# A change to a kernel

A Trainium2 kernel in raw Bass. Each change is traced through the code before it is run; then its result is given, and at the end why.

## The inputs

From the reference program:

~~~python
D_MODEL = 1024
BATCH = 1
SEQ = 1024
DEPTH = 2
N_HEADS_A = 8
HEAD_DIM_A = 64
ROPE_DIM_A = HEAD_DIM_A // 4
DILATED_BRANCHES = ((128, 1), (512, 4), (2048, 16))
MLA_HEADS = 8
MLA_NOPE = 64
MLA_ROPE = 32
MLA_V = 64
MLA_Q_RANK = 256
MLA_KV_RANK = 128
ROPE_THETA = 500000.0
Q_BLOCK = 128
MIX_A = N_HEADS_A * HEAD_DIM_A
MIX_B = MLA_HEADS * MLA_V
ATTN_IN = 3 * MIX_A + MLA_Q_RANK + MLA_KV_RANK + MLA_ROPE
D_INNER = 2 * D_MODEL
SSD_HEADDIM = 64
SSD_HEADS = D_INNER // SSD_HEADDIM
SSD_GROUPS = 4
D_STATE = 128
D_CONV = 4
CHUNK = 256
XBC_DIM = D_INNER + 2 * SSD_GROUPS * D_STATE
SSD_IN = D_INNER + XBC_DIM + SSD_HEADS
N_GROUPS = 4
EXPERTS_PER_GROUP = 8
N_EXPERTS = N_GROUPS * EXPERTS_PER_GROUP
TOP_K_IN_GROUP = 2
D_EXPERT = 512
MOE_BLOCK = 128
NORM_EPS = 1e-6
kernel_name = 'hybrid_dilated_mla_ssd_hmoe'
~~~

The reference program's inputs, by name, type and shape:

~~~text
x: float32 [1, 1024, 1024]
positions: int32 [1, 1024]
attn_norm: float32 [1, 1024]
w_in_attn: float32 [1, 1024, 1952]
mla_q_norm: float32 [1, 256]
w_uq: float32 [1, 256, 768]
mla_kv_norm: float32 [1, 128]
w_ukv: float32 [1, 128, 1024]
w_out_attn: float32 [1, 1024, 1024]
ssd_norm: float32 [1, 1024]
w_in_ssd: float32 [1, 1024, 5152]
conv_w: float32 [1, 4, 3072]
conv_b: float32 [1, 3072]
dt_bias: float32 [1, 32]
a_log: float32 [1, 32]
d_skip: float32 [1, 32]
gate_norm: float32 [1, 2048]
w_out_ssd: float32 [1, 2048, 1024]
moe_norm: float32 [2, 1024]
w_group: float32 [2, 1024, 4]
b_group: float32 [2, 4]
w_router: float32 [2, 1024, 32]
b_router: float32 [2, 32]
w_gate: float32 [2, 32, 1024, 512]
w_up: float32 [2, 32, 1024, 512]
w_down: float32 [2, 32, 512, 1024]
final_norm: float32 [1024]
~~~

## The kernel

This version passes the check below. Parts that the changes do not touch are left out, as marked.

~~~python
import math
from contextlib import ExitStack
import numpy as np
import concourse.bass as bass
from concourse import mybir
F32 = mybir.dt.float32
I32 = mybir.dt.int32
F32R = mybir.dt.float32r
ALU = mybir.AluOpType
ACT = mybir.ActivationFunctionType
AX = mybir.AxisListType
P = 128
D = 1024
S = 1024
NT = S // P
# ... lines 16 to 34 left out
NBLK = NE + 2 * S // P
# ... lines 36 to 51 left out
C_ID = 0
C_FREQ = C_ID + P
C_EARLY = C_FREQ + NFREQ
C_MASKA = C_EARLY
C_MASKB = C_MASKA + S
C_UPPER = C_MASKB + S
C_STRICT = C_UPPER + P
C_ONES = C_STRICT + P
C_IOTA = C_ONES + P
C_TOK = C_IOTA + P
C_DESC = C_TOK + 2 * NT
C_GDESC = C_DESC + EPG
C_BLK = C_GDESC + NG
NC_ = C_BLK + (NBLK - NE)
def constants():
    c = np.zeros((P, NC_), np.float32)
    c[:, C_ID:C_ID + P] = np.eye(P)
    q = np.arange(P)[:, None]
    dist = q + (S - P) - np.arange(S)[None, :]
    many = sum(((dist >= 0) & (dist <= w) & (dist % d == 0)).astype(np.float64) for w, d in BRANCHES)
    c[:, C_MASKA:C_MASKA + S] = np.where(many > 0, -np.log(np.maximum(many, 1)), -NEG)
    c[:, C_MASKB:C_MASKB + S] = np.where(dist >= 0, 0.0, -NEG)
    i = np.arange(P)[None, :]
    c[:, C_UPPER:C_UPPER + P] = q <= i
    c[:, C_STRICT:C_STRICT + P] = q < i
    c[:, C_ONES:C_ONES + P] = 1.0
    c[:, C_IOTA:C_IOTA + P] = i
    c[:, C_TOK:C_TOK + 2 * NT] = q + P * np.arange(2 * NT)[None, :] - NO_ROW
    def frequencies(rot):
        return (np.float32(THETA) ** (-np.arange(0, rot, 2, dtype=np.float32) / np.float32(rot))).astype(np.float32)
    c[:, C_FREQ:C_FREQ + NFREQ] = np.concatenate([s * frequencies(rot) for rot in (ROPE_A, ROPE_B) for s in (-1, 1)])
    c[:, C_DESC:C_DESC + EPG] = EPG - np.arange(EPG)
    c[:, C_GDESC:C_GDESC + NG] = NG - np.arange(NG)
    c[:, C_BLK:C_BLK + NBLK - NE] = np.arange(NBLK - NE)
    return c
PRIMED = 4
class Stage:
    spent = []
    def __init__(self, nc, name):
        self.nc, self.name, self.ctx, self.sems = nc, name, ExitStack(), []
    def __enter__(self):
        return self
    def sb(self, name, shape, dt=F32):
        return self.ctx.enter_context(self.nc.sbuf_tensor(f"{self.name}_{name}", shape, dt))
    def ps(self, name, shape, dt=F32):
        return self.ctx.enter_context(self.nc.psum_tensor(f"{self.name}_{name}", shape, dt))
    def sem(self, name):
        s = self.nc.alloc_semaphore(f"{self.name}_{name}")
        self.sems.append(s)
        return s
    def block(self, clear=True):
# ... lines 103 to 109 stand in the diff
            Stage.spent = Stage.spent + self.sems
class Names:
    pass
def bits(x):
    return x.bitcast(F32)
def split_product(nc, out, left, right, start, stop):
    (lh, ll), (rh, rl) = left, right
    nc.tensor.matmul(out, lh, rh, start=start, stop=False)
    nc.tensor.matmul(out, lh, rl, start=False, stop=False)
    return nc.tensor.matmul(out, ll, rh, start=False, stop=stop)
def keep_busy(nc, K, out, n):
    for _ in range(n):
        nc.tensor.transpose(out, K.ident, K.ident)
class Chain:
    def __init__(self, eng, sem, base=0):
        self.eng, self.sem, self.base, self.n = eng, sem, base, 0
    def __call__(self, ins):
        self.n += 1
        ins.then_inc(self.sem, 1)
        self.eng.wait_ge(self.sem, self.base + self.n)
LOW = QR + KVR + ROPE_B
BLOCKS = ((0, MIX_A), (MIX_A, MIX_A), (3 * MIX_A, LOW), (2 * MIX_A, MIX_A))
Q_BLK, K_BLK, L_BLK, V_BLK = range(4)
def project_stage(nc, K, A, F):
    UNITS = [(b, t) for b in range(len(BLOCKS)) for t in range(NT)]
    NU, NQK = len(UNITS), 2 * NT
    NW = ND * len(BLOCKS)
    RAW, RING, TOK, BANKS = 6, 9, 3, 3
    with Stage(nc, "proj") as st:
        HH, HL = (st.sb(n, [P, ND, S], F32R) for n in ("x_high", "x_low"))
        raw = [K.gain[:, j * HALF:(j + 1) * HALF] for j in range(2)] + [st.sb(f"raw{j}", [P, HALF]) for j in range(2, RAW)]
        wh, wl = ([st.sb(f"{n}{j}", [P, HALF], F32R) for j in range(RING)] for n in ("w_high", "w_low"))
        tok = [st.sb(f"tok{j}", [P, HA, DH]) for j in range(TOK)]
        cols = [st.sb(f"cols{a}", [P, HA // 2, P]) for a in range(2)]
        pos, posf = st.sb("pos", [NT, P], I32), st.sb("posf", [NT, P])
        ss, rstd = st.sb("ss", [P, NT]), st.sb("rstd", [P, NT])
        ss2, rstd2 = st.sb("ss2", [P, 2, NT]), st.sb("rstd2", [P, 2, NT])
        ta, tb = st.sb("rope_a", [P, HA, ROPE_A]), st.sb("rope_b", [P, HA, ROPE_A])
        kb = st.sb("rope_kb", [P, NT, ROPE_B])
        gains = st.sb("gain_rows", [2 * ND, P])
        junk2 = st.sb("junk2", [P, QR + KVR])
        ka = junk2[:, 0:NT * ROPE_B].rearrange("p (t n) -> p t n", n=ROPE_B)
        flat = F.low[:, :, :].rearrange("p t n -> p (t n)")
        junk, spare = flat[:, 2 * D:3 * D], st.sb("spare", [P, 1])
        ang, turns = (x[:, 0:NT * NFREQ].rearrange("p (t n) -> p t n", n=NFREQ) for x in (tok[1][:, :, :].rearrange("p h n -> p (h n)"), tok[2][:, :, :].rearrange("p h n -> p (h n)")))
        pm = [st.ps(f"pm{j}", [P, HALF]) for j in range(BANKS)]
        px = [st.ps(f"px{h}", [P, ND // 2, P]) for h in range(2)]
        pt = [st.ps(f"pt{a}", [P, HA // 2, P]) for a in range(2)]
        pp = st.ps("pp", [P, 4, P])
        consts_in, vecs_in, pos_in, rest_in, gains_out = (st.sem(n) for n in ("consts_in", "vecs_in", "pos_in", "rest_in", "gains_out"))
        x_loaded = [st.sem(f"x_loaded{t}") for t in range(NT)]
        raw_loaded = [st.sem(f"raw_loaded{j}") for j in range(RAW)]
        stored = [st.sem(f"stored{a}") for a in range(2)]
        pos_cast, pos_turned, angle, sine, gains_turned, gains_kept = (st.sem(n) for n in (
            "pos_cast", "pos_turned", "angle", "sine", "gains_turned", "gains_kept"))
        one, squares, mean, root, inverse, x_turned, x_high, x_low = (st.sem(n) for n in (
            "one", "squares", "mean", "root", "inverse", "x_turned", "x_high_ready", "x_low_ready"))
# ... lines 167 to 196 left out
        def _(sp):
# ... lines 198 to 205 left out
            def store(i):
# ... lines 207 to 209 left out
                sp.dma_start(dst[:, :, tile(t)], cols[i % 2][:, :, :]).then_inc(stored[i % 2], 16)
# ... lines 211 to 236 left out
            for a in range(2):
                sp.wait_ge(stored[a], 16 * (NQK // 2))
# ... lines 239 to 289 left out
        def _(act):
# ... lines 291 to 300 left out
            def take_root(t):
                act.wait_ge(mean, t + 1)
                nc.scalar.activation(rstd[:, t:t + 1], ss[:, t:t + 1], ACT.Sqrt).then_inc(root, 1)
# ... lines 304 to 327 left out
            nc.scalar.activation(spare[:, :], spare[:, :], ACT.Sqrt)
# ... lines 329 to 353 left out
        def _(dve):
# ... lines 355 to 360 left out
            def square(t):
# ... lines 362 to 366 left out
                V.tensor_scalar(ss[:, t:t + 1], ss[:, t:t + 1], 1.0 / D, EPS, ALU.mult, ALU.add).then_inc(mean, 1)
            def invert(t):
                dve.wait_ge(root, t + 1)
# ... lines 370 to 409 left out
            def keep(i):
                dve.wait_ge(turned, i + 1)
                if i >= 2:
                    dve.wait_ge(stored[i % 2], 16 * (i // 2))
# ... lines 414 to 442 left out
            V.memset(spare[:, :], 1.0).then_inc(one, 1)
# ... lines 444 to 617 left out
def attention_stage(nc, K, early_dma):
    PAIRS = (HA + HB) // 2
    STEPS = [(p, t) for p in range(PAIRS) for t in range(NT)]
    NS, RING, BANKS, EARLY = len(STEPS), 4, 2, HALF // P
    with Stage(nc, "att") as st:
        qk = [st.sb(f"qk{a}", [P, 4, S]) for a in range(2)]
        pr = [st.sb(f"pr{n}", [P, S]) for n in range(RING)]
# ... lines 625 to 627 left out
        sc = [st.ps(f"sc{a}", [P, S]) for a in range(2)]
# ... lines 629 to 737 left out
        def _(dve):
            def mask(s, a):
# ... lines 740 to 747 left out
                nc.vector.tensor_tensor_reduce(pr[n % RING][:, 0:w], sc[a][:, 0:w], m[:, S - w:S], 1.0, -NEG, ALU.add, ALU.min,
# ... lines 749 to 811 left out
def out_stage(nc, K, A):
    with Stage(nc, "out") as st:
        wh, wl = (st.sb(n, [P, ND, D], F32R) for n in ("w_high", "w_low"))
        oh, ol = ([st.sb(f"{n}{a}", [P, ND, P], F32R) for a in range(2)] for n in ("o_high", "o_low"))
        py = [st.ps(f"py{a}", [P, D]) for a in range(2)]
        junk, spare = st.sb("junk", [P, D]), st.sb("spare", [P, 1])
# ... lines 818 to 821 left out
        mean, root, rstd_ok = (st.sem(n) for n in ("mean", "root", "rstd_ready"))
# ... lines 823 to 848 left out
        def _(act):
# ... lines 850 to 858 left out
            nc.scalar.activation(spare[:, :], K.ones[:, 0:1], ACT.Sqrt)
# ... lines 860 to 866 left out
            act.wait_ge(mean, 1)
            nc.scalar.activation(K.rstd[:, 0:NT - 1], K.rstd[:, 0:NT - 1], ACT.Sqrt).then_inc(root, 1)
            square(NT - 1)
        @block.vector
        def _(dve):
# ... lines 872 to 882 left out
            for t in range(NT):
# ... lines 884 to 888 left out
                if t == NT - 2:
                    dve.wait_ge(squares, NT - 1)
                    V.tensor_scalar(K.rstd[:, 0:NT - 1], K.ssq[:, 0:NT - 1], 1.0 / D, EPS, ALU.mult, ALU.add).then_inc(mean, 1)
                    dve.wait_ge(root, 1)
                    V.reciprocal(K.rstd[:, 0:NT - 1], K.rstd[:, 0:NT - 1]).then_inc(rstd_ok, 1)
                    dve.wait_ge(rstd_ok, 1)
# ... lines 895 to 899 left out
def attention_layer(nc, K, A):
    with Stage(nc, "attn_layer") as outer:
        ctx, K.wo_loaded = outer.ctx, outer.sem("wo_loaded")
        def sb(name, shape):
            return ctx.enter_context(nc.sbuf_tensor(name, shape, F32))
        K.first, K.first_in = [K.gain[:, n * HALF:(n + 1) * HALF] for n in range(2)], outer.sem("first_in")
        K.kr_stored = outer.sem("shared_stored")
        K.q_stored, K.k_stored = ([outer.sem(f"{n}_stored{a}") for a in range(2)] for n in "qk")
        with ExitStack() as early:
            def tmp(name, shape, dt=F32):
                return early.enter_context(nc.sbuf_tensor(name, shape, dt))
# ... lines 911 to 916 left out
        K.B2, K.B1 = (sb(n, [P, ND, S]) for n in ("B2", "B1"))
        K.B3 = K.X
# ... lines 919 to 924 left out
def ssd_project_stage(nc, K, A):
# ... lines 926 to 928 left out
    NTILES, RAW, PAR, BANKS, RING = len(TILES), 3, range(2), 4, 3
# ... lines 930 to 952 left out
    with Stage(nc, "sproj") as st:
        raw = [K.gain[:, :], st.sb("raw1", [P, D]), K.pre[:, 4 * S + 2 * (LEFT + S):5 * S + 2 * (LEFT + S)]]
        with ExitStack() as early:
            hn = [early.enter_context(nc.sbuf_tensor(f"sproj_hn{a}", [P, D], F32))[:, :] for a in PAR]
# ... lines 957 to 961 left out
        acc, c, u = ([K.pre[:, first + a * w:first + (a + 1) * w] for a in PAR] for first, w in ((0, S), (2 * S, S), (4 * S, LEFT + S)))
# ... lines 963 to 968 left out
        ss, rstd, spare = st.sb("ss", [P, NT]), st.sb("rstd", [P, NT]), st.sb("spare", [P, 1])
# ... lines 970 to 985 left out
        squares, mean, root, inverted, scaled, x_turned, x_high, x_low, gained = (st.sem(n) for n in (
            "squares", "mean", "root", "inverted", "scaled", "x_turned", "x_high", "x_low", "gained"))
# ... lines 988 to 1011 left out
        def _(sp):
# ... lines 1013 to 1016 left out
            def rows_of(t):
                for k in PAR:
                    if t >= RING:
                        sp.wait_ge(added[k], t - RING + 1)
                    r = k * S + t * P
# ... lines 1022 to 1119 left out
        def _(act):
# ... lines 1121 to 1161 left out
            def take_root(t):
                act.wait_ge(mean, t + 1)
                nc.scalar.activation(ss[:, t:t + 1], ss[:, t:t + 1], ACT.Sqrt).then_inc(root, 1)
# ... lines 1165 to 1172 left out
            nc.scalar.activation(spare[:, :], K.ones[:, 0:1], ACT.Sqrt)
# ... lines 1174 to 1242 left out
        def _(dve):
# ... lines 1244 to 1265 left out
            def convolve(i):
# ... lines 1267 to 1272 left out
                V.tensor_scalar(acc[a][:, :], u[a][:, 0:S], tap[:, t, 0:1], None, ALU.mult).then_inc(steps, 1)
                for n in range(1, CONV):
                    dve.wait_ge(steps, (CONV - 1) * i + n)
                    last = V.scalar_tensor_tensor(out=acc[a][:, :], in0=u[a][:, n:n + S], scalar=tap[:, t, n:n + 1], in1=acc[a][:, :],
# ... lines 1277 to 1319 left out
            def average(t):
                dve.wait_ge(squares, t + 1)
                V.tensor_scalar(ss[:, t:t + 1], ss[:, t:t + 1], 1.0 / D, EPS, ALU.mult, ALU.add).then_inc(mean, 1)
            def invert(t):
                dve.wait_ge(root, t + 1)
# ... lines 1325 to 1391 left out
def scan_stage(nc, K, A, early_dma):
    GW, KT = HG * HD, HG * HD // P
    ITEMS = [(g, c) for g in range(G) for c in range(NT)]
    NI, RING, LOAD = len(ITEMS), 4, 4
    with Stage(nc, "scan") as st:
# ... lines 1397 to 1408 left out
        px, py = ([st.ps(f"{n}{a}", [P, GW]) for a in PAR] for n in ("px", "py"))
# ... lines 1410 to 1472 left out
        def _(pe):
# ... lines 1474 to 1487 left out
            def back(n):
# ... lines 1489 to 1513 left out
            for n in range(NI):
                if n + 1 < NI:
                    front(n + 1)
                back(n)
# ... lines 1518 to 1558 left out
        def _(dve):
# ... lines 1560 to 1580 left out
            def back(n):
# ... lines 1582 to 1604 left out
            for n in range(NI):
                if n + 1 < NI:
                    front(n + 1)
                back(n)
# ... lines 1609 to 1638 left out
def ssd_out_stage(nc, K, A):
# ... lines 1640 to 1642 left out
    with Stage(nc, "sout") as st:
# ... lines 1644 to 1648 left out
        py = [st.ps(f"py{a}", [P, D]) for a in range(2)]
        junk = st.sb("junk", [P, D])
        mean, root, rstd_ok, scaled, turned, high_ok, low_ok, w_high, w_low, done, added, squares, gain_in = (st.sem(n) for n in (
            "mean", "root", "rstd_ready", "scaled", "turned", "high_ready", "low_ready", "w_high_ready", "w_low_ready",
# ... lines 1653 to 1667 left out
        def _(act):
# ... lines 1669 to 1674 left out
            act.wait_ge(mean, 1)
            nc.scalar.activation(K.ss[:, :, :], K.ss[:, :, :], ACT.Sqrt).then_inc(root, 1)
# ... lines 1677 to 1695 left out
            act.wait_ge(mean, 2)
            nc.scalar.activation(K.rstd[:, 0:NT - 1], K.rstd[:, 0:NT - 1], ACT.Sqrt).then_inc(root, 1)
            square(ITEMS - 1)
        @block.vector
        def _(dve):
# ... lines 1701 to 1712 left out
            V.tensor_scalar(K.ss[:, :, :], K.ss[:, :, :], 1.0 / (DI // G), EPS, ALU.mult, ALU.add).then_inc(mean, 1)
            dve.wait_ge(root, 1)
            V.reciprocal(K.ss[:, :, :], K.ss[:, :, :]).then_inc(rstd_ok, 1)
            dve.wait_ge(rstd_ok, 1)
# ... lines 1717 to 1737 left out
            V.tensor_scalar(K.rstd[:, 0:NT - 1], K.ssq[:, 0:NT - 1], 1.0 / D, EPS, ALU.mult, ALU.add).then_inc(mean, 1)
            dve.wait_ge(root, 2)
            V.reciprocal(K.rstd[:, 0:NT - 1], K.rstd[:, 0:NT - 1]).then_inc(rstd_ok, 1)
            dve.wait_ge(rstd_ok, 2)
# ... lines 1742 to 1778 left out
def ssd_layer(nc, K, A):
    with Stage(nc, "ssd_layer") as outer:
        ctx, K.wo_loaded = outer.ctx, outer.sem("wo_loaded")
        def sb(name, shape):
            return ctx.enter_context(nc.sbuf_tensor(name, shape, F32))
        K.heads, K.ss = sb("heads", [P, 7, NT, HS]), sb("gate_ss", [P, NT, G])
        W = HG * HALF
        X = HG * HD // P * HALF
        K.pre = sb("pre", [P, W + X + 2 * (HALF + CONV - 1)])
        K.sums = K.pre[:, 0:W].rearrange("p (h n) -> p h n", n=HALF)
        K.xT = K.pre[:, W:W + X].rearrange("p (k n) -> p k n", n=HALF)
        K.bT, K.cT = (K.pre[:, W + X + n * HALF:W + X + (n + 1) * HALF] for n in range(2))
        K.first_loaded, K.first_sums = outer.sem("first_loaded"), outer.sem("first_sums")
        def first_operands(sp):
            sp.dma_start(K.bT, K.XC[DI // P, :, 0:HALF]).then_inc(K.first_loaded, 16)
            sp.dma_start(K.cT, K.XC[DI // P + G, :, 0:HALF]).then_inc(K.first_loaded, 16)
            sp.dma_start(K.xT, K.XC[0:HG * HD // P, :, 0:HALF].rearrange("k p n -> p k n")).then_inc(K.first_loaded, 16)
            sp.dma_start(K.sums, K.CSR[0:HG, 0:HALF].partition_broadcast(P)).then_inc(K.first_sums, 16)
        K.first_operands = first_operands
        with ExitStack() as early:
            K.HH, K.HL = (early.enter_context(nc.sbuf_tensor(f"ssd_{n}", [P, ND, S], F32R)) for n in ("high", "low"))
            ssd_project_stage(nc, K, A)
        K.w_out = sb("w_out", [P, DI // P // 2, D])
        K.y_first = [sb(f"y_first{a}", [P, G // 2, DI // G]) for a in range(2)]
        K.y_loaded = [outer.sem(f"y_loaded{a}") for a in range(2)]
        def out_weights(sp, k):
            if k < DI // P // 2:
                sp.dma_start(K.w_out[:, k, :], A["w_out_ssd"][k * P:(k + 1) * P, :]).then_inc(K.wo_loaded, 16)
        scan_stage(nc, K, A, out_weights)
        ssd_out_stage(nc, K, A)
def plan_stage(nc, K, A, layer, M, first_weights):
    C, T2, RING, CH = K.consts, 2 * NT, 4, 2 * P
    PACK = 4096
    HALVES = P // 2 + NL
    with Stage(nc, f"plan{layer}") as st:
        wr = st.sb("wr", [P, ND, NL])
        rstd = K.rstd
        gf = K.gain
        hn = K.hn_first + [st.sb(f"hn{a}", [P, D])[:, :] for a in range(2, RING)]
        hT = [st.sb(f"hT{a}", [P, ND, CH]) for a in range(2)]
        lt, fold = st.sb("lt", [HALVES, S]), st.sb("fold", [HALVES, NL])
        L = st.sb("L", [P, NT, NL])
        gm, gv, m1, m2, ex, den, gden = (st.sb(n, [P, NT]) for n in ("gm", "gv", "m1", "m2", "ex", "den", "gden"))
        eden = [st.sb(f"eden{k}", [P, NT]) for k in range(2)]
        goh, gt = st.sb("goh", [P, NT, NG]), st.sb("gt", [P, NT, NG])
        pick = st.sb("pick", [P, NT, EPG, NG])
        ing, et = st.sb("ing", [P, NT, EPG]), st.sb("et", [P, NT, EPG])
        oh = [st.sb(f"oh{k}", [P, NT, EPG]) for k in range(2)]
        either = st.sb("either", [P, NT, EPG])
        choice = st.sb("choice", [P, 2, NT, NE])
        both = st.sb("both", [P, NT, NE])
        before = st.sb("before", [P, NT, NE])
        cum = st.sb("cum", [P, NT, NE])
        prod = st.sb("prod", [P, 2, NT, NE])
        count, more, diag = (st.sb(n, [P, NE]) for n in ("count", "more", "diag"))
        mine = st.sb("mine", [P, 1])
        rank, extra, where, expert, start, first = (st.sb(n, [P, T2]) for n in ("rank", "extra", "where", "expert", "start", "first"))
        planf = st.sb("planf", [P, 1 + NE])
        row1, col1 = st.sb("row1", [P, T2, P]), st.sb("col1", [P, T2, NBLK])
        second = st.sb("second", [P, NBLK])
        tp = [st.ps(f"tp{a}", [P, ND, P]) for a in range(2)]
        lg = [st.ps(f"lg{a}", [P, HALF]) for a in range(2)]
# ... lines 1841 to 1848 stand in the diff
            "chain", "exp_in", "exp_done", "chosen", "counted", "mine_ready", "firsts", "one_hot", "placed", "cleared"))
        stored = [st.sem(f"stored{a}") for a in range(RING)]
        block = st.block()
        @block.sync
        def _(sp):
            for j in range(2):
                sp.dma_start(wr[:, j * (ND // 2):(j + 1) * (ND // 2), :],
                             A["w_route"][layer].rearrange("(k p j) n -> j p k n", p=P, j=2)[j]).then_inc(wr_loaded, 16)
            for s in M.primed:
                sp.sem_inc(s, PRIMED)
            for t in range(NT):
                if t >= 2:
                    sp.wait_ge(rows, t - 1)
                sp.dma_start(K.HN[t * P:(t + 1) * P, :], hn[t % RING]).then_inc(stored[t % RING], 16)
            first_weights(sp)
            for a in range(RING):
                sp.wait_ge(stored[a], 16 * (NT // RING))
        @block.gpsimd
        def _(pool):
            nc.gpsimd.memset(lt[P // 4:P // 2, :], 0.0).then_inc(lt_clear, 1)
            pool.wait_ge(lt_clear, 1)
# ... lines 1870 to 1875 stand in the diff
                if t >= 2:
                    pe.wait_ge(rows, t - 1)
                    pe.wait_ge(kept, t - 1)
                for j in range(ND):
                    last = nc.tensor.transpose(tp[t % 2][:, j, :], hn[t % RING][:, j * P:(j + 1) * P], K.ident)
                last.then_inc(turned, 1)
            def logits_of(j):
                pe.wait_ge(kept, 2 * j + 2)
                if j >= 2:
                    pe.wait_ge(lt_ok, j - 1)
                for k in range(ND):
                    first = k % 2 * P // 2
                    last = nc.tensor.matmul(lg[j % 2][first:first + NL, 0:CH], wr[:, k, :], hT[j % 2][:, k, :], start=(k < 2), stop=(k >= ND - 2))
                last.then_inc(by_expert, 1)
            def keep_busy(n):
                for _ in range(n):
                    nc.tensor.matmul(tp[0][:, 0:4, :], K.ident, C[:, C_UPPER:C_UPPER + HALF], start=True, stop=True)
            def turn_back(j):
                pe.wait_ge(lt_ok, j + 1)
                for t in (2 * j, 2 * j + 1):
                    last = nc.tensor.matmul(plogits[:, t, :], lt[:, t * P:(t + 1) * P], fold[:, :], start=True, stop=True)
                last.then_inc(logits, 1)
            turn(0)
            turn(1)
            pe.wait_ge(wr_loaded, 32)
            pe.wait_ge(fold_ok, 1)
            for j in range(NT // 2):
                if j + 1 < NT // 2:
                    turn(2 * j + 2)
                    turn(2 * j + 3)
                logits_of(j)
                if j:
                    turn_back(j - 1)
            turn_back(NT // 2 - 1)
            keep_busy(6)
            pe.wait_ge(chosen, 1)
            nc.tensor.matmul(pcum[:, 1, :, :], K.ones, both[:, :, :], start=True, stop=True)
            nc.tensor.matmul(pcum[:, 0, :, :], K.strict, both[:, :, :], start=True, stop=True).then_inc(counted, 1)
            keep_busy(2)
            pe.wait_ge(mine_ok, 1)
            nc.tensor.matmul(pfirst, mine[:, 0:1].to_broadcast([P, P]), K.strict[:, 0:NE], start=True, stop=True).then_inc(firsts, 1)
            keep_busy(8)
            for n in range(T2):
                if n % NT == 0:
                    pe.wait_ge(onehot, n // NT + 1)
                last = nc.tensor.matmul(ptab, row1[:, n, :], col1[:, n, :], start=(n == 0), stop=(n == T2 - 1))
            last.then_inc(placed, 1)
        @block.scalar
        def _(act):
            act.wait_ge(mean, 1)
            nc.scalar.activation(rstd[:, NT - 1:], rstd[:, NT - 1:], ACT.Sqrt).then_inc(root, 1)
            def keep_logits(j):
                act.wait_ge(by_expert, j + 1)
                act.wait_ge(lt_clear, 1)
# ... lines 1930 to 1946 left out
        def _(dve):
            step = Chain(dve, chain)
            V = nc.vector
            def over(x, shape, axis):
                return x.unsqueeze(axis).to_broadcast(shape)
# ... lines 1952 to 1964 left out
            V.tensor_scalar(rstd[:, NT - 1:], K.ssq[:, NT - 1:], 1.0 / D, EPS, ALU.mult, ALU.add).then_inc(mean, 1)
            V.tensor_tensor(fold[:, :], K.ident[0:HALVES, 0:NL], K.ident[0:HALVES, P // 2:P // 2 + NL], ALU.add).then_inc(fold_ok, 1)
            for t in range(2, NT):
                if t == NT - 1:
                    dve.wait_ge(root, 1)
                    V.reciprocal(rstd[:, t:], rstd[:, t:]).then_inc(rstd_ok, 1)
                    dve.wait_ge(rstd_ok, 1)
                if t >= RING:
                    dve.wait_ge(turned, t - RING + 1)
                    dve.wait_ge(stored[t % RING], 16 * (t // RING))
# ... lines 1975 to 1991 left out
            V.tensor_tensor(both[:, :, :].rearrange("p t (g e) -> p t g e", g=NG), *chosen_of(either), ALU.mult).then_inc(chosen, 1)
            V.tensor_tensor(ex[:, :], m2[:, :], m1[:, :], ALU.subtract).then_inc(expin, 1)
            for k in range(2):
                step(V.tensor_tensor(choice[:, k, :, :].rearrange("p t (g e) -> p t g e", g=NG), *chosen_of(oh[k]), ALU.mult))
            for k in range(2):
                step(V.scalar_tensor_tensor(out=expert[:, k * NT:(k + 1) * NT], in0=gden[:, :], scalar=-float(EPG), in1=eden[k][:, :],
                                            op0=ALU.mult, op1=ALU.subtract))
            step(V.tensor_scalar(expert[:, :], expert[:, :], float(NG * EPG + EPG), None, ALU.add))
            dve.wait_ge(counted, 1)
            step(V.tensor_reduce(count[:, :], pcum[:, 1, :, :].rearrange("p t e -> p e t"), AX.X, ALU.add))
            step(V.tensor_scalar(more[:, :], count[:, :], -1.0, 0.0, ALU.add, ALU.max))
            whole(more[:, :], more[:, :], P)
            V.tensor_tensor_reduce(diag[:, :], more[:, :], K.ident[:, 0:NE], 1.0, 0.0, ALU.mult, ALU.add, mine[:, :]).then_inc(mine_ok, 1)
            step(V.memset(before[:, 0, :], 0.0))
            for t in range(NT - 1):
                step(V.tensor_tensor(before[:, t + 1, :], before[:, t, :], pcum[:, 1, t, :], ALU.add))
            step(V.tensor_tensor(cum[:, :, :], before[:, :, :], pcum[:, 0, :, :], ALU.add))
            dve.wait_ge(firsts, 1)
            step(V.scalar_tensor_tensor(out=cum[:, :, :], in0=over(pfirst, [P, NT, NE], 1), scalar=float(PACK), in1=cum[:, :, :],
                                        op0=ALU.mult, op1=ALU.add))
            for k in range(2):
                step(V.tensor_tensor(prod[:, k, :, :], choice[:, k, :, :], cum[:, :, :], ALU.mult))
            step(V.tensor_reduce(rank[:, :], prod[:, :, :, :].rearrange("p k t e -> p (k t) e"), AX.X, ALU.add))
            for part, unit in ((first, PACK), (extra, P)):
                whole(part[:, :], rank[:, :], unit)
                step(V.scalar_tensor_tensor(out=rank[:, :], in0=part[:, :], scalar=-float(unit), in1=rank[:, :], op0=ALU.mult, op1=ALU.add))
            step(V.tensor_tensor(start[:, :], first[:, :], extra[:, :], ALU.add))
            step(V.scalar_tensor_tensor(out=start[:, :], in0=start[:, :], scalar=float(NE - 1), in1=expert[:, :], op0=ALU.add, op1=ALU.subtract))
            step(V.tensor_scalar(extra[:, :], extra[:, :], 0.0, None, ALU.is_gt))
            step(V.tensor_tensor(start[:, :], start[:, :], extra[:, :], ALU.mult))
            step(V.tensor_tensor(where[:, :], expert[:, :], start[:, :], ALU.add))
            for h in range(2):
                part = slice(h * NT, (h + 1) * NT)
                shape = [P, NT, NBLK]
                V.tensor_tensor(row1[:, part, :], over(C[:, C_IOTA:C_IOTA + P], [P, NT, P], 1), over(rank[:, part], [P, NT, P], 2), ALU.is_equal)
                step(V.tensor_tensor(col1[:, part, :], over(C[:, C_IOTA:C_IOTA + NBLK], shape, 1), over(where[:, part], shape, 2), ALU.is_equal))
                V.tensor_tensor(col1[:, part, :], col1[:, part, :], over(C[:, C_TOK + h * NT:C_TOK + (h + 1) * NT], shape, 2),
                                ALU.mult).then_inc(onehot, 1)
            dve.wait_ge(expd, 2)
            step(V.tensor_reduce(gv[:, :], gt[:, :, :], AX.X, ALU.add))
            step(V.tensor_scalar(den[:, :], ex[:, :], 1.0, None, ALU.add))
            step(V.tensor_tensor(den[:, :], den[:, :], gv[:, :], ALU.mult))
            step(V.reciprocal(K.weight[:, 0, :], den[:, :]))
            step(V.tensor_tensor(K.weight[:, 1, :], K.weight[:, 0, :], ex[:, :], ALU.mult))
            step(V.memset(M.tokens[:, NBLK:], NO_ROW))
            step(V.tensor_tensor(M.upto[:, :], pfirst, more[:, :], ALU.add))
            step(V.tensor_copy(planf[:, 1:1 + NE], C[:, C_IOTA:C_IOTA + NE]))
            step(V.tensor_scalar(planf[:, 0:1], M.upto[:, NE - 1:NE], 1.0, None, ALU.add))
            whole(planf[:, 0:1], planf[:, 0:1], 2)
            step(V.tensor_scalar(planf[:, 0:1], planf[:, 0:1], float(NE // 2 - 1), None, ALU.add))
            step(V.tensor_copy(M.plan[:, 0:1 + NE], planf[:, :]))
# ... lines 2043 to 2049 stand in the diff
    FK = DE // P
    PIECES, AHEAD = 12, 3
    HALF_K = ND // 2
    with Stage(nc, f"moe{layer}") as st:
        wh, wl = ([st.sb(f"{n}{j}", [P, PIECE], F32R) for j in range(SPLIT_SLOTS)] for n in ("w_high", "w_low"))
        pick, back = ([st.sb(f"{n}{a}", [P, 1], I32) for a in range(2)] for n in ("pick", "back"))
        spare, unused = st.sb("spare", [P, 4], I32), st.sb("unused", [P, 4], I32)
        xg, gathered = M.xg, M.gathered
        xh, xl = ([st.sb(f"{n}{a}", [P, ND, P], F32R) for a in range(2)] for n in ("x_high", "x_low"))
        sg, hid = st.sb("sg", [P, DE]), st.sb("hid", [P, DE])
        owner = hid[:, :].rearrange("p (b e) -> p b e", e=NE)
        ownerf = sg[:, 0:NBLK - NE]
        hh, hl = ([st.sb(f"{n}{a}", [P, FK, P], F32R) for a in range(2)] for n in ("h_high", "h_low"))
        y = [st.sb(f"y{a}", [P, D]) for a in range(2)]
        pg, pu = st.ps("pg", [P, DE]), st.ps("pu", [P, DE])
        px, ph = st.ps("px", [P, FK, P]), st.ps("ph", [P, FK, P])
        py = [st.ps(f"py{a}", [P, D]) for a in range(2)]
        w_high, w_low, w_used, x_turned, x_high, x_low = M.w_high, M.w_low, M.w_used, M.x_turned, M.x_high, M.x_low
        h_turned, h_high, h_low, silu_done, hid_ok, y_kept = M.h_turned, M.h_high, M.h_low, M.silu_done, M.hid_ok, M.y_kept
        stored = [st.sem(f"stored{a}") for a in range(2)]
        picked, ready = M.picked, M.ready
        cleared, owners, planned = (st.sem(n) for n in ("cleared", "owners", "planned"))
        block = st.block(clear=False)
        def rounds_less_one(eng):
            return eng.value_load(M.plan[0:1, 0:1], min_val=NE // 2 - 1, max_val=NBLK // 2 - 1)
        def turned_first(a):
            return py[a][:, :].rearrange("p (k n) -> p k n", n=P)
        def ahead(i, c):
            return (i, c + AHEAD) if c + AHEAD < PIECES else (i + 1, c + AHEAD - PIECES)
        @block.sync
        def _(sp):
            n = rounds_less_one(sp)
            sp.wait_ge(planned, 1)
            def expert(b):
                return sp.value_load(M.plan[0:1, bass.ds(b + 1, 1)], min_val=0, max_val=NE - 1)
            def load(i, c, e):
                j = c % RAW_SLOTS
                sp.wait_ge(w_low, i * PIECES + (c - RAW_SLOTS + 1) + PRIMED)
                sp.dma_start(M.place(c), M.piece(c, e)).then_inc(M.raw_loaded[j], 16)
            with sp.Fori(0, n) as i:
                e = [expert(i * 2), expert(i * 2 + 1)]
                for c in range(RAW_SLOTS, PIECES):
                    load(i, c, e[BLOCK_OF[c]])
                e = [expert(i * 2 + 2), expert(i * 2 + 3)]
                for c in range(RAW_SLOTS):
                    load(i + 1, c, e[BLOCK_OF[c]])
            e = [expert(n * 2), expert(n * 2 + 1)]
            for c in range(RAW_SLOTS, PIECES):
                load(n, c, e[BLOCK_OF[c]])
            if layer:
                sp.dma_start(K.gain[:, :], A["final_norm"].partition_broadcast(P)).then_inc(K.final_in, 16)
            for a in range(2):
                sp.wait_ge(stored[a], n * 16 + 32)
            for k in range(2):
                sp.dma_start(K.y_rows[k], Y[k * S:k * S + P, :]).then_inc(K.y_in[k], 16)
        @block.gpsimd
        def _(pool):
            n = rounds_less_one(pool)
            def gather(b, a, done):
                nc.gpsimd.tensor_copy(pick[a][:, :], M.tokens[:, bass.ds(b, 1)]).then_inc(picked[a], 1)
                pool.wait_ge(picked[a], done + 1 + PRIMED)
                nc.gpsimd.tensor_tensor(spare[:, a:a + 1], pick[a][:, :], pick[a][:, :], ALU.add)
                nc.gpsimd.indirect_dma_start(out=xg[a][:, :], out_offset=None, in_=K.HN[:, :],
                                             in_offset=bass.IndirectOffsetOnAxis(ap=pick[a][:, :], axis=0),
                                             bounds_check=S - 1, oob_is_err=False).then_inc(gathered[a], 16)
            def scatter(i, a):
                pool.wait_ge(stored[a], i * 16 + 16)
                nc.gpsimd.tensor_copy(back[a][:, :], M.rows[:, bass.ds(i * 2 + a, 1)]).then_inc(ready[a], 1)
                pool.wait_ge(ready[a], i + 1 + PRIMED)
                pool.wait_ge(y_kept, i * 2 + a + 1 + PRIMED)
# ... lines 2120 to 2129 stand in the diff
                pool.dma_start(K.unused[a * P:(a + 1) * P, :], unused[:, :]).then_inc(stored[a], 16)
            for a in range(2):
                pool.wait_ge(gathered[a], 16)
                pool.wait_ge(x_turned, 2 * (a + 1) + PRIMED)
                gather(2 + a, a, 0)
            with pool.Fori(0, n) as i:
                for a in range(2):
                    pool.wait_ge(gathered[a], i * 16 + 32)
                    pool.wait_ge(x_turned, i * 4 + (4 + 2 * (a + 1)) + PRIMED)
                    gather(i * 2 + (4 + a), a, i + 1)
                for a in range(2):
                    scatter(i, a)
            for a in range(2):
                scatter(n, a)
                pool.wait_ge(gathered[a], n * 16 + 32)
            pool.nop()
        @block.tensor
        def _(pe):
            n = rounds_less_one(pe)
            def turn_x(i, a, half):
                seq = 2 * a + half
                pe.wait_ge(gathered[a], i * 16 + 16)
                pe.wait_ge(x_low, i * 4 + seq + PRIMED)
                for j in range(FK):
                    c = (half * FK + j) * P
                    last = nc.tensor.transpose(px[:, j, :], xg[a][:, c:c + P], K.ident)
                last.then_inc(x_turned, 1)
            def first(i, c, a, out, half):
                j = c % SPLIT_SLOTS
                h, l = (w[j][:, :].rearrange("p (k n) -> p k n", n=DE) for w in (wh, wl))
                pe.wait_ge(w_low, i * PIECES + c + 1 + PRIMED)
                for k in range(HALF_K):
                    kk = half * HALF_K + k
                    x = k % 2 * (ND // 2) + kk // 2
                    last = split_product(nc, out[:, :], (xh[a][:, x, :], xl[a][:, x, :]), (h[:, k, :], l[:, k, :]), kk == 0, kk == ND - 1)
                last.then_inc(w_used, 1)
            def down(i, c, a, half):
                j = c % SPLIT_SLOTS
                h, l = (w[j][:, :].rearrange("p (k n) -> p k n", n=D) for w in (wh, wl))
                pe.wait_ge(w_low, i * PIECES + c + 1 + PRIMED)
                for k in range(FK // 2):
                    kk = half * (FK // 2) + k
                    for cols in (slice(0, HALF), slice(HALF, D)):
                        last = split_product(nc, py[a][:, cols], (hh[a][:, kk, :], hl[a][:, kk, :]), (h[:, k, cols], l[:, k, cols]),
                                             kk == 0, kk == FK - 1)
                last.then_inc(w_used, 1)
            def turn_h(i, a):
                pe.wait_ge(hid_ok, i * 2 + a + 1 + PRIMED)
                pe.wait_ge(h_low, i * 2 + a + PRIMED)
                for j in range(FK):
                    last = nc.tensor.transpose(ph[:, j, :], hid[:, j * P:(j + 1) * P], K.ident)
                last.then_inc(h_turned, 1)
            def round_(i, more):
                pe.wait_ge(x_low, i * 4 + 2 + PRIMED)
                pe.wait_ge(silu_done, i * 2 + PRIMED)
                first(i, 0, 0, pg, 0)
                first(i, 1, 0, pg, 1)
                pe.wait_ge(hid_ok, i * 2 + PRIMED)
                first(i, 2, 0, pu, 0)
                first(i, 3, 0, pu, 1)
                if more:
                    turn_x(i + 1, 0, 0)
                pe.wait_ge(x_low, i * 4 + 4 + PRIMED)
                pe.wait_ge(silu_done, i * 2 + 1 + PRIMED)
                first(i, 4, 1, pg, 0)
                first(i, 5, 1, pg, 1)
                turn_h(i, 0)
                if more:
                    turn_x(i + 1, 0, 1)
# ... lines 2199 to 2214 left out
            for a in range(2):
                pe.wait_ge(gathered[a], 16)
                for j in range(ND):
                    last = nc.tensor.transpose(turned_first(a)[:, j, :], xg[a][:, j * P:(j + 1) * P], K.ident)
# ... lines 2219 to 2223 left out
            for a in range(2):
                pe.wait_ge(stored[a], n * 16 + 32)
        @block.scalar
        def _(act):
# ... lines 2228 to 2245 left out
            def keep_y(i, a):
                act.wait_ge(w_used, i * PIECES + (2 * a + 10) + PRIMED)
                act.wait_ge(stored[a], i * 16 + 16)
# ... lines 2249 to 2288 left out
        def _(dve):
# ... lines 2290 to 2336 left out
            V.tensor_tensor(owner, M.upto[:, :].unsqueeze(1).to_broadcast(shape),
                            C[:, C_BLK:C_BLK + NBLK - NE].unsqueeze(2).to_broadcast(shape), ALU.is_le).then_inc(owners, 1)
            dve.wait_ge(owners, 1)
            V.tensor_reduce(ownerf, owner, AX.X, ALU.add).then_inc(owners, 1)
            dve.wait_ge(owners, 2)
            V.tensor_scalar(ownerf, ownerf, float(NE - 1), None, ALU.min).then_inc(owners, 1)
            dve.wait_ge(owners, 3)
            V.tensor_copy(M.plan[:, 1 + NE:], ownerf).then_inc(planned, 1)
# ... lines 2345 to 2352 left out
def combine_stage(nc, K, name, final=None):
    RING, OUT = 4, 4
    with Stage(nc, name) as st:
        rows = [[K.y_rows[k]] + [st.sb(f"rows{k}{a}", [P, D])[:, :] for a in range(1, RING)] for k in range(2)]
        junk, spare = st.sb("junk", [P, D]), st.sb("spare", [P, 1])
# ... lines 2358 to 2364 left out
        squares, mean, root, inverted, scaled, turned, kept, high_ok, lowered = (st.sem(n) for n in (
            "squares", "mean", "root", "inverted", "scaled", "turned", "kept", "high_ready", "lowered"))
        stored = [st.sem(f"stored{a}") for a in range(OUT)]
# ... lines 2368 to 2371 left out
        def _(sp):
            for t in range(1, NT):
                for k in range(2):
                    if t >= RING:
                        sp.wait_ge(added[k], t - RING + 1)
                    r = k * S + t * P
                    sp.dma_start(rows[k][t % RING], K.Y[r:r + P, :]).then_inc(got[k][t % RING], 16)
        @block.vector
        def _(dve):
# ... lines 2381 to 2390 left out
            def average(t):
                dve.wait_ge(squares, t + 1)
                V.tensor_scalar(ss[:, t:t + 1], ss[:, t:t + 1], 1.0 / D, EPS, ALU.mult, ALU.add).then_inc(mean, 1)
            def invert(t):
                dve.wait_ge(root, t + 1)
                V.reciprocal(rstd[:, t:t + 1], ss[:, t:t + 1]).then_inc(inverted, 1)
            def finish(t):
                if final is not None:
# ... lines 2399 to 2401 left out
                    if t >= OUT:
                        dve.wait_ge(stored[t % OUT], 16 * (t // OUT))
# ... lines 2404 to 2424 left out
        def _(act):
# ... lines 2426 to 2430 left out
            def take_root(t):
                act.wait_ge(mean, t + 1)
                nc.scalar.activation(ss[:, t:t + 1], ss[:, t:t + 1], ACT.Sqrt).then_inc(root, 1)
# ... lines 2434 to 2441 left out
            def store(t):
                for n, cols in enumerate(parts(t)):
                    act.wait_ge(scaled, t + 1 + n)
                    act.dma_start(K.out[t * P:(t + 1) * P, cols], hn[t % OUT][:, cols]).then_inc(stored[t % OUT], 16)
            nc.scalar.activation(spare[:, :], K.ones[:, 0:1], ACT.Sqrt)
# ... lines 2447 to 2459 left out
            if final is not None:
                for a in range(OUT):
                    act.wait_ge(stored[a], 16 * (NT // OUT + (a == OUT - 1)))
# ... lines 2463 to 2482 left out
def moe_layer(nc, K, A, layer):
    M = Names()
    with Stage(nc, f"moes{layer}") as st:
        M.raw = [st.sb(f"raw{j}", [P, PIECE]) for j in range(RAW_SLOTS)]
        M.raw_loaded = [st.sem(f"raw_loaded{j}") for j in range(RAW_SLOTS)]
        M.plan, M.upto = st.sb("plan", [P, 1 + NBLK], I32), st.sb("upto", [P, NE])
        M.tokens, M.rows = st.sb("tokens", [P, NBLK + 4], I32), st.sb("rows", [P, NBLK], I32)
        source = {kind: A[f"w_{kind}"][layer].rearrange("e (k p j) n -> e p k (j n)", p=P, j=2) for kind in ("gate", "up")}
        source['down'] = A["w_down"][layer].rearrange("e (k p) n -> e p k n", p=P)
        def piece(c, e):
            w = source[KIND_OF[c]]
            k = w.shape[2] // 2
            return w[bass.ds(e, 1), :, c % 2 * k:(c % 2 + 1) * k, :].rearrange("a p k n -> p (a k) n")
        def place(c):
            return M.raw[c % RAW_SLOTS][:, :].rearrange("p (k n) -> p k n", n=D)
        M.piece, M.place = piece, place
# ... lines 2499 to 2501 left out
        M.xg = [st.sb(f"xg{a}", [P, D]) for a in range(2)]
        M.gathered = [st.sem(f"gathered{a}") for a in range(2)]
        M.w_high, M.w_low, M.w_used = (st.sem(n) for n in ("w_high_ready", "w_low_ready", "w_used"))
        M.x_turned, M.x_high, M.x_low = (st.sem(n) for n in ("x_turned", "x_high_ready", "x_low_ready"))
        M.h_turned, M.h_high, M.h_low = (st.sem(n) for n in ("h_turned", "h_high_ready", "h_low_ready"))
        M.silu_done, M.hid_ok, M.y_kept = (st.sem(n) for n in ("silu_done", "hidden", "y_kept"))
        M.picked, M.ready = ([st.sem(f"{n}{a}") for a in range(2)] for n in ("picked", "back_ready"))
        M.primed = [M.w_high, M.w_low, M.w_used, M.x_turned, M.x_high, M.x_low, M.h_turned, M.h_high, M.h_low,
                    M.silu_done, M.hid_ok, M.y_kept, *M.picked, *M.ready]
        plan_stage(nc, K, A, layer, M, first_weights)
        expert_stage(nc, K, A, layer, M)
def program(nc, A, out):
    K = Names()
    Stage.spent = []
    K.out = out
    K.QA = nc.dram_tensor("QA", (HA, DH, S), F32).ap()
    K.KA = nc.dram_tensor("KA", (HA, DH, S), F32).ap()
    K.QB = nc.dram_tensor("QB_", (HB, KB, S), F32).ap()
    K.KB = nc.dram_tensor("KB_", (HB, KB, S), F32).ap()
    K.HN = nc.dram_tensor("HN", (S, D), F32).ap()
    K.Z, K.YS = (nc.dram_tensor(n, (S, DI), F32).ap() for n in ("Z", "YS"))
    K.XC = nc.dram_tensor("XC", (XBC // P, P, S), F32).ap()
    K.CSR = nc.dram_tensor("CSR", (HS, S), F32).ap()
    K.G = nc.dram_tensor("G", (2, D), F32).ap()
    K.unused = nc.dram_tensor("unused", (2 * P, 4), I32).ap()
    K.Y = nc.dram_tensor("Y", (2 * S, D), F32).ap()
    with ExitStack() as ctx:
        def sb(name, shape):
            return ctx.enter_context(nc.sbuf_tensor(name, shape, F32))
        K.X, K.consts, K.vecs = sb("X", [P, NT, D]), sb("consts", [P, NC_]), sb("vecs", [P, NV])
        K.gain = sb("gain", [P, D])
        K.ssq, K.weight = sb("ssq", [P, NT]), sb("weight", [P, 2, NT])
        c = K.consts
        K.ident = c[:, C_ID:C_ID + P]
        K.maskA, K.maskB = c[:, C_MASKA:C_MASKA + S], c[:, C_MASKB:C_MASKB + S]
        K.y_rows = K.hn_first = [K.maskA, K.maskB]
        K.rstd = sb("rstd", [P, NT])
        whole = ctx.enter_context(Stage(nc, "whole"))
        K.y_in, K.final_in = [whole.sem(f"y_in{k}") for k in range(2)], whole.sem("final_in")
        K.upper, K.strict, K.ones = (c[:, n:n + P] for n in (C_UPPER, C_STRICT, C_ONES))
# ... lines 2542 to 2548 left out
def arrange(inputs):
# ... lines 2550 to 2560 left out
    conv = np.concatenate([a["conv_w"][0], a["conv_b"][0][None]], axis=0)
    wr = np.concatenate([a["w_group"], a["w_router"]], axis=2)
    out = {
        "consts": constants(), "vecs": np.concatenate(vecs, axis=1),
        "x": a["x"].reshape(S, D), "positions": a["positions"].reshape(S),
        "w_in_attn": a["w_in_attn"][0],
        "w_uq": np.concatenate([uq[:, :, NOPE:], uq[:, :, :NOPE]], axis=2).reshape(QR, HB * KB),
# ... lines 2568 to 2574 left out
def declare(nc, arrays):
    A = {n: nc.dram_tensor(f"in_{n}", v.shape, mybir.dt.from_np(v.dtype), kind="ExternalInput").ap() for n, v in arrays.items()}
    out = nc.dram_tensor("out", (S, D), F32, kind="ExternalOutput").ap()
    program(nc, A, out)
def kernel(**inputs):
# ... lines 2580 to 2585 left out
    return r.results[0]["out"].reshape(1, S, D)
~~~

## The check

Each version is built for the chip and then run in the instruction-level simulator with its race detector on. The run must end, and the outputs must be finite and agree with the reference within bounds. A version can fail by a data race, a semaphore race, a deadlock, NaN or inf, wrong values, a read of memory that it has not written, or a refusal by the build. The simulator fills memory that was never written with NaN and refuses most reads of bytes that still belong to an earlier tile.

## Change 1, to the kernel above

~~~diff
--- before.py
+++ after.py
@@ -103,7 +103,7 @@
         if clear and Stage.spent:
             self.nc.clear_and_free_semaphores(Stage.spent)
             Stage.spent = []
-        return self.ctx.enter_context(self.nc.Block())
+        return self.ctx.enter_context(self.nc.Block(no_gpsimd_drain=True))
     def __exit__(self, kind, *rest):
         self.ctx.close()
         if kind is None:
@@ -1841,8 +1841,8 @@
         plg, pcum = st.ps("plg", [P, HALF]), st.ps("pcum", [P, 2, NT, NE])
         plogits = plg[:, 0:NT * NL].rearrange("p (t n) -> p t n", n=NL)
         ptab, pfirst = lg[0][:, 0:NBLK], lg[1][:, 0:NE]
-        wr_loaded, fold_ok, lt_clear, mean, root, rstd_ok = (st.sem(n) for n in (
-            "wr_loaded", "fold_ready", "logits_cleared", "mean", "root", "rstd_ok"))
+        wr_loaded, fold_ok, lt_clear, mean, root, rstd_ok, tokens_ok = (st.sem(n) for n in (
+            "wr_loaded", "fold_ready", "logits_cleared", "mean", "root", "rstd_ok", "tokens_ready"))
         rows, turned, kept, by_expert, lt_ok, logits = (st.sem(n) for n in (
             "rows", "turned", "kept", "by_expert", "logits_kept", "logits"))
         chain, expin, expd, chosen, counted, mine_ok, firsts, onehot, placed, cleared = (st.sem(n) for n in (
@@ -1870,6 +1870,13 @@
             for a in range(2):
                 nc.gpsimd.memset(M.xg[a][:, :], 0.0).then_inc(cleared, 1)
             pool.wait_ge(cleared, 2)
+            for a in range(RING):
+                pool.wait_ge(stored[a], 16 * (NT // RING))
+            pool.wait_ge(tokens_ok, 1)
+            for a in range(2):
+                nc.gpsimd.indirect_dma_start(out=M.xg[a][:, :], out_offset=None, in_=K.HN[:, :],
+                                             in_offset=bass.IndirectOffsetOnAxis(ap=M.tokens[:, a:a + 1], axis=0),
+                                             bounds_check=S - 1, oob_is_err=False).then_inc(M.gathered[a], 16)
         @block.tensor
         def _(pe):
             def turn(t):
@@ -2043,7 +2050,7 @@
             dve.wait_ge(placed, 1)
             step(V.tensor_scalar(second[:, :], ptab, float(S - NO_ROW), -float(S), ALU.is_ge, ALU.mult))
             V.scalar_tensor_tensor(out=M.tokens[:, 0:NBLK], in0=ptab, scalar=float(NO_ROW), in1=second[:, :], op0=ALU.add,
-                                   op1=ALU.add)
+                                   op1=ALU.add).then_inc(tokens_ok, 1)
             step(V.tensor_scalar(M.rows[:, :], ptab, float(NO_ROW), None, ALU.add))
 def expert_stage(nc, K, A, layer, M):
     Y = K.Y
@@ -2120,10 +2127,6 @@
                 nc.gpsimd.tensor_tensor(spare[:, 2 + a:3 + a], back[a][:, :], back[a][:, :], ALU.add)
                 nc.gpsimd.indirect_dma_start(out=Y[:, :], out_offset=bass.IndirectOffsetOnAxis(ap=back[a][:, :], axis=0),
                                              in_=y[a][:, :], in_offset=None, bounds_check=2 * S - 1, oob_is_err=False).then_inc(stored[a], 16)
-            for a in range(2):
-                nc.gpsimd.indirect_dma_start(out=xg[a][:, :], out_offset=None, in_=K.HN[:, :],
-                                             in_offset=bass.IndirectOffsetOnAxis(ap=M.tokens[:, a:a + 1], axis=0),
-                                             bounds_check=S - 1, oob_is_err=False).then_inc(gathered[a], 16)
             nc.gpsimd.memset(unused[:, :], 0).then_inc(cleared, 1)
             pool.wait_ge(cleared, 1)
             for a in range(2):
~~~

### Trace

1. The diff, hunk by hunk.
- `Stage.block` now opens every Block with `no_gpsimd_drain=True`; this touches the end of every stage.
- The plan stage adds one semaphore, `tokens_ok`; seven names meet seven strings.
- The plan stage's gpsimd block gains four waits on `stored[a]`, one on `tokens_ok`, and two indirect gathers `K.HN` to `M.xg[a]`, which raise `M.gathered[a]` by 16.
- The vector write of `M.tokens[:, 0:NBLK]` gains `.then_inc(tokens_ok, 1)`.
- The expert stage loses the same two gathers.

2. Do the gathers read finished rows of `K.HN`? SP stores tile t with `.then_inc(stored[t % RING], 16)`, RING = 4, NT = 8. Slot 0 takes tiles 0 and 4, slot 3 takes tiles 3 and 7, so each semaphore ends at 32. The pool waits for `16 * (NT // RING)` = 32 on all four. Thirty-two is the full sum of both DMAs, so no partial count can satisfy it. Could two stores sharing one semaphore confuse the earlier vector wait? Tile 4 is rewritten only after `dve.wait_ge(stored[t % RING], 16 * (t // RING))` = 16, and its store follows `rows`; only one store per slot is in flight. All 1024 rows have landed before either gather.

3. Are the offsets ready? The gathers read `M.tokens[:, 0:1]` and `[:, 1:2]`. The writer is the `scalar_tensor_tensor` on `[:, 0:NBLK]`, and the increment sits on that instruction itself, so it fires on completion. The only other printed write, the memset of `[:, NBLK:]`, touches other columns and is waited by `step`. The tile is I32, as before. `tokens_ok` reaches exactly 1 and the pool waits for 1.

4. Does the gather race with the zero fill of `M.xg`? Each memset carries `.then_inc(cleared, 1)` and `pool.wait_ge(cleared, 2)` stands before the gathers. Out-of-range tokens are skipped by `bounds_check=S - 1, oob_is_err=False`, and those rows keep the zeros. `M.xg` belongs to the outer stage `moes{layer}`, so closing the plan stage does not release it while the DMA is in flight. `M.tokens` has the same owner, and no printed expert line writes it.

5. Could the new waits form a cycle? `stored` depends on SP, `rows` and the vector engine. `tokens_ok` depends on `placed`, which depends on `onehot`. The pool's contributions, `lt_clear` and `cleared`, come before the new waits. The vector stream needs nothing later from the pool, and SP's `first_weights` is outside the chain. The pool therefore reaches both gathers and then the end of the block.

6. Counts on `M.gathered[a]` in the expert stage. The first gather gives 16; the one in the prologue gives 32; n loop trips give 16n + 32. The prologue waits for 16 and for `x_turned`, and PE waits for 16 before its transposes. Trip i = 0 waits for 32 before issuing the next gather. The final wait is `n * 16 + 32`. All agree with the gather moved, because nothing resets the semaphore: the expert stage uses `st.block(clear=False)`, and `gathered` joins `Stage.spent` only when the outer stage exits.

7. Which waits went with the removed lines? None; the pair had no wait of its own. Its neighbours are now `scatter`'s definition and `memset(unused)`, followed by `pool.wait_ge(cleared, 1)`. `unused` lies in memory that the plan stage may have used, but the gather touches `M.xg`, `M.tokens` and DRAM only. The plan pool's `lt` memset was already waited through `lt_clear`.

8. Stale semaphores: plan-stage `stored`, `tokens_ok` and `cleared` are allocated apart from the expert stage's, since the plan's are freed only by a later clearing block. One more semaphore is added; the total in use cannot be formed from the printed lines.

9. What does the missing gpsimd drain expose? A pool instruction with no waited increment may still be running when the next stage reuses its bytes. In the plan stage, every memset is waited; both DMAs are carried by `gathered`. In the expert stage, `pick` and `back` copies are waited through `picked` and `ready`, `unused` through `cleared`, and the scatters through `stored[a]` at `n * 16 + 32` on SP and PE.

10. One expert write is left: `tensor_tensor(spare[:, 2 + a:3 + a], back[a], back[a])`, without an increment. `spare` is released when the stage closes, and `combine_stage` allocates over it. Is its last write, in `scatter(n, 1)`, ordered before that reuse? It is followed on the same pool queue by the scatter that raises `stored[1]`, whose full count other engines await, and then by a wait on `gathered`. The Trainium skill's GPSIMD Engine Reference says each Q7 core runs its shares in order but that consecutive pool instructions are no barrier between cores. The descriptor cores therefore do not strictly prove that the other cores finished the `spare` write. In time it is a one-column add, and a DMA of about two microseconds is awaited after it, so only a formal race is conceivable. Whether the builder's block end still orders the pool by its barrier is not printed, so this stays a residual risk.

11. Clears: the next `clear=True` block clears spent semaphores. The expert's pool increments have all been awaited by then: gathers by the pool, scatters by SP and PE. In other stages the pool blocks are left out, and an unwaited pool instruction there cannot be judged.

12. Legality: the indirect gather has the same operands and engine as the removed one. SBUF growth is none. `M.tokens`, `M.xg` and `M.gathered` must exist before `plan_stage`; `M.xg` and `M.gathered` are printed above the call.

13. Weighing: the riskiest new access is the gather of `K.HN` through `M.tokens` in the plan stage, closed by the 32-count waits and `pool.wait_ge(tokens_ok, 1)`, with readers closed by `gathered[a]` at 16. The remaining doubt is a data race over undrained pool work such as `spare`. The printed lines show no certain failure, so a pass is forecast.

Verdict before the run: it passes the check (chance of passing: 77 in 100).

### Result

The version failed with a data race.

~~~text
RaceCondition: Single-core race (core 0)
WRITE(sproj_gate_high0) without proper synchronization with prior op READ(moe0_back1) which is Pool instruction #204, but this WRITE is only synchronized with Pool instructions through #203.
Prior Instruction I-8046 :  PL TensorTensor wait:S[moes0_y_kept]>=R[Pool_tmp_8043] out=[dt.int32@moe0_spare_set+3:[[4, 128], [1, 1]]] in=[dt.int32@moe0_back1_set:[[1, 128], [1, 1]], dt.int32@moe0_back1_set:[[1, 128], [1, 1]]] op=AluOpType.add 
Current Instruction I-11479 : ACT Activation wait:S[sproj_raw_loaded0]>=16 out=[dt.float32r@sproj_gate_high0_set:[[1024, 128], [1, 512]]] in=[dt.float32@gain_set:[[1024, 128], [1, 512]], 0, dt.float32@vecs_set+24:[[219, 128], [1, 1]], 0] func=ActivationFunctionType.Copy 
~~~

## Trying a fix

Step 10 found it. Pool #204 (I-8046) is the last scatter's `spare` add, reading `moe0_back1`; I-11479 is the Activation writing `sproj_gate_high0`, ordered only through #203. Without the drain, Pool completion past #204 must be awaited, once, at the pool block's end.

~~~diff
--- before.py
+++ after.py
@@ -2146,4 +2146,6 @@
                 scatter(n, a)
                 pool.wait_ge(gathered[a], n * 16 + 32)
+            nc.gpsimd.memset(unused[:, :], 0).then_inc(cleared, 1)
+            pool.wait_ge(cleared, 2)
             pool.nop()
         @block.tensor
~~~

Each Q7 core runs its shares in order, so completion of a 128-partition memset follows the add on every core; the awaited count is 1 + 1 = 2. The first DMAs out of `unused` were awaited through `stored` before the final scatters. No memory or semaphore is added. The main risk is an unwaited Pool instruction in left-out lines of a later stage, hidden until now. Chance of passing: 80 in 100.

The patched version passed the check.

The pass confirms that awaiting a Pool completion after the last add orders that add before later reuse of its bytes; the patched version was not run on a chip. It cures the fault and keeps both the early gathers and the missing drain, at the price of one extra memset and wait in each expert stage. An increment on the `spare` add in `scatter`, awaited at the end, would also have served.

## Why change 1 failed

The deciding rule comes from the message: an engine that overwrites bytes which a Pool compute instruction reads must be synchronized with that instruction's completion, through an awaited completion increment or a Pool drain that covers it, and its place in the Pool queue alone does not give that. The semaphore of the indirect DMA behind the add reports the DMA's completion, not the add's. A later Pool compute instruction over all 128 partitions can stand in, because each core works in order. Before the change, the Pool drain at the block's end covered the add.

Chip harm is unclear. No printed line reads `spare`, so a late read of `back1` alone would spoil nothing, while a late write of `spare` could spoil a later tensor. The last scatter's DMA, whose completion is awaited, lies between the add and the end of the expert stage, but no bound on a core's lag is given.

The trace in hindsight. Step 10 reached the right instruction and dismissed it: "so only a formal race is conceivable". The check counts formal races, and elapsed time orders nothing. It also left the block end open as "not printed", although the flag's name says that the Pool drain is what goes.

Step 9 is incomplete where it says "`pick` and `back` copies are waited through `picked` and `ready`": those semaphores cover the copies' writes, while the add reads `back` afterwards without an increment. Step 10 is false where it says "One expert write is left": the like add in `gather` writes `spare` without an increment too, though the awaited increments of later Pool copies cover it.

Step 10 looked for the reuse in `combine_stage`; the reported one is in the ssd projection and concerns `back1`, not `spare`. Step 13 then weighed this as mere doubt, though the printed add in `scatter` plainly has no increment.

To carry over. When an end-of-block Pool drain is removed, find each Pool compute instruction whose bytes later work reuses or reads. Before that work put another Pool drain that the later work's engine is ordered behind, or an awaited completion increment on the instruction itself or on a later Pool compute instruction. This holds for a read whose bytes are later overwritten as well as for a write. A following DMA's semaphore does not stand in for it.
